# Rescheduled start of the hymba layer: first-unit load and rounding, key/value evacuation, and the timing of the token norm, tables and attention steps

A Trainium2 kernel in Tile, reviewed for correctness before it was run.

## The reference

~~~python
import math
import jax, jax.numpy as jnp
from jax import lax
import numpy as np
D_MODEL = 2048
BATCH = 1
SEQ = 256
DEPTH = 1
MIX_WIDTH = D_MODEL
HEAD_DIM = 128
ATTN_WIDTH = MIX_WIDTH // 2
ATTN_HEADS = ATTN_WIDTH // HEAD_DIM
KV_HEADS = 2
GQA_GROUP = ATTN_HEADS // KV_HEADS
WINDOW = 128
ATTN_BLOCK = 128
ROPE_THETA = 10000.0
GLA_WIDTH = MIX_WIDTH - ATTN_WIDTH
GLA_HEADS = 4
GLA_KEY_WIDTH = GLA_WIDTH // 2
GLA_DK = GLA_KEY_WIDTH // GLA_HEADS
GLA_DV = GLA_WIDTH // GLA_HEADS
GLA_DECAY_RANK = 16
GLA_GATE_NORMALIZER = 16.0
GLA_CHUNK = 64
D_FF = 5632
CONV_WIDTH = 3
NORM_EPS = 1e-6
IN_WIDTHS = (ATTN_WIDTH,
             KV_HEADS * HEAD_DIM,
             KV_HEADS * HEAD_DIM,
             GLA_KEY_WIDTH,
             GLA_KEY_WIDTH,
             GLA_WIDTH,
             GLA_WIDTH,
             GLA_DECAY_RANK,
             GLA_DECAY_RANK)
IN_TOTAL = sum(IN_WIDTHS)
kernel_name = "hymba_style_swa_gla_convffn_encoder"
def rms_norm(x, g):
    xf = x.astype(jnp.float32)
    y = xf * lax.rsqrt(jnp.mean(xf * xf, axis=-1, keepdims=True) + NORM_EPS)
    return (y * g.astype(jnp.float32)).astype(x.dtype)
def rope(x, pos):
    half = x.shape[-1] // 2
    inv = 1.0 / (ROPE_THETA ** (jnp.arange(half, dtype=jnp.float32) / half))
    ang = pos.astype(jnp.float32)[:, None] * inv[None, :]
    cos = jnp.cos(ang)[:, None, :]
    sin = jnp.sin(ang)[:, None, :]
    xf = x.astype(jnp.float32)
    x1, x2 = xf[..., :half], xf[..., half:]
    return jnp.concatenate([x1 * cos - x2 * sin, x2 * cos + x1 * sin], axis=-1).astype(x.dtype)
def window_attention(q, k, v, sink):
    B, T, HQ, D = q.shape
    nb = T // ATTN_BLOCK
    qb = q.reshape(B, nb, ATTN_BLOCK, KV_HEADS, GQA_GROUP, D)
    pad = ((0, 0), (ATTN_BLOCK, ATTN_BLOCK), (0, 0), (0, 0))
    kb = jnp.pad(k, pad).reshape(B, nb + 2, ATTN_BLOCK, KV_HEADS, D)
    vb = jnp.pad(v, pad).reshape(B, nb + 2, ATTN_BLOCK, KV_HEADS, D)
    kw = jnp.concatenate([kb[:, :-2], kb[:, 1:-1], kb[:, 2:]], axis=2)
    vw = jnp.concatenate([vb[:, :-2], vb[:, 1:-1], vb[:, 2:]], axis=2)
    s = jnp.einsum('bnqhgd,bnshd->bhgnqs', qb, kw).astype(jnp.float32) * (D ** -0.5)
    qi = jnp.arange(ATTN_BLOCK)[:, None]
    sj = jnp.arange(3 * ATTN_BLOCK)[None, :]
    rel = sj - ATTN_BLOCK - qi
    kpos = jnp.arange(nb)[:, None, None] * ATTN_BLOCK - ATTN_BLOCK + sj[None]
    mask = (jnp.abs(rel) <= WINDOW)[None] & (kpos >= 0) & (kpos < T)
    s = jnp.where(mask, s, -jnp.inf)
    sk = sink.astype(jnp.float32).reshape(KV_HEADS, GQA_GROUP)[None, :, :, None, None, None]
    m = jnp.maximum(jnp.max(s, axis=-1, keepdims=True), sk)
    p = jnp.exp(s - m)
    p = p / (jnp.sum(p, axis=-1, keepdims=True) + jnp.exp(sk - m))
    o = jnp.einsum('bhgnqs,bnshd->bnqhgd', p.astype(v.dtype), vw)
    return o.reshape(B, T, HQ * D)
def gla_chunked(q, k, v, g, strict):
    B, H, T, DK = q.shape
    DV = v.shape[-1]
    C = GLA_CHUNK
    n = T // C
    q = q.reshape(B, H, n, C, DK)
    k = k.reshape(B, H, n, C, DK)
    g = g.reshape(B, H, n, C, DK)
    v = v.reshape(B, H, n, C, DV)
    b = jnp.cumsum(g, axis=3)
    b_last = b[:, :, :, -1:, :]
    b_ref = b[:, :, :, C // 2:C // 2 + 1, :]
    a = jnp.einsum('bhnid,bhnjd->bhnij', q * jnp.exp(b - b_ref), k * jnp.exp(b_ref - b))
    mask = jnp.tril(jnp.ones((C, C), dtype=bool), -1 if strict else 0)
    a = jnp.where(mask, a, 0.0)
    o_intra = jnp.einsum('bhnij,bhnje->bhnie', a, v)
    q_in = q * jnp.exp(b)
    k_out = k * jnp.exp(b_last - b)
    chunk_decay = jnp.exp(b_last[:, :, :, 0, :])
    def step(state, inp):
        qc, kc, vc, dc = inp
        o = jnp.einsum('bhid,bhde->bhie', qc, state)
        state = state * dc[..., None] + jnp.einsum('bhjd,bhje->bhde', kc, vc)
        return state, o
    s0 = jnp.zeros((B, H, DK, DV), jnp.float32)
    xs = (jnp.moveaxis(q_in, 2, 0), jnp.moveaxis(k_out, 2, 0),
          jnp.moveaxis(v, 2, 0), jnp.moveaxis(chunk_decay, 2, 0))
    _, o_inter = lax.scan(step, s0, xs)
    o_inter = jnp.moveaxis(o_inter, 0, 2)
    return (o_intra + o_inter).reshape(B, H, T, DV)
def bidirectional_gla(q, k, v, lr_f, lr_b, wa2_f, ba_f, wa2_b, ba_b, gate, out_norm_g):
    B, T, _ = q.shape
    f32 = jnp.float32
    def heads(t, d):
        return jnp.transpose(t.astype(f32).reshape(B, T, GLA_HEADS, d), (0, 2, 1, 3))
    qh = heads(q, GLA_DK) * (GLA_DK ** -0.5)
    kh = heads(k, GLA_DK)
    vh = heads(v, GLA_DV)
    g_f = jax.nn.log_sigmoid((lr_f @ wa2_f + ba_f).astype(f32)) / GLA_GATE_NORMALIZER
    g_b = jax.nn.log_sigmoid((lr_b @ wa2_b + ba_b).astype(f32)) / GLA_GATE_NORMALIZER
    gf = heads(g_f, GLA_DK)
    gb = heads(g_b, GLA_DK)
    o_fwd = gla_chunked(qh, kh, vh, gf, strict=False)
    flip = lambda t: jnp.flip(t, axis=2)
    o_bwd = flip(gla_chunked(flip(qh), flip(kh), flip(vh), flip(gb), strict=True))
    o = jnp.transpose(o_fwd + o_bwd, (0, 2, 1, 3)).astype(v.dtype)
    o = rms_norm(o, out_norm_g)
    o = o * jax.nn.silu(gate.reshape(B, T, GLA_HEADS, GLA_DV))
    return o.reshape(B, T, GLA_WIDTH)
def conv_gated_ffn(h, w_up, conv_w, conv_b, w_down):
    u = h @ w_up
    up_ = jnp.pad(u, ((0, 0), (1, 1), (0, 0)))
    u = up_[:, :-2] * conv_w[0] + up_[:, 1:-1] * conv_w[1] + up_[:, 2:] * conv_w[2] + conv_b
    gate, val = jnp.split(u, 2, axis=-1)
    return (jax.nn.silu(gate) * val) @ w_down
def hybrid_layer(x, norm1_g, w_in, q_norm_g, k_norm_g, sink, wa2_f, ba_f, wa2_b, ba_b,
                 gla_out_norm_g, w_out, norm2_g, w_up, conv_w, conv_b, w_down):
    B, T, _ = x.shape
    pos = jnp.arange(T, dtype=jnp.int32)
    h = rms_norm(x, norm1_g)
    proj = h @ w_in
    offsets = []
    acc = 0
    for w in IN_WIDTHS[:-1]:
        acc += w
        offsets.append(acc)
    q_a, k_a, v_a, q_g, k_g, v_g, gate_g, lr_f, lr_b = jnp.split(proj, offsets, axis=-1)
    qa = rope(rms_norm(q_a.reshape(B, T, ATTN_HEADS, HEAD_DIM), q_norm_g), pos)
    ka = rope(rms_norm(k_a.reshape(B, T, KV_HEADS, HEAD_DIM), k_norm_g), pos)
    va = v_a.reshape(B, T, KV_HEADS, HEAD_DIM)
    o_attn = window_attention(qa, ka, va, sink)
    o_gla = bidirectional_gla(q_g, k_g, v_g, lr_f, lr_b, wa2_f, ba_f, wa2_b, ba_b,
                              gate_g, gla_out_norm_g)
    x = x + jnp.concatenate([o_attn, o_gla], axis=-1) @ w_out
    x = x + conv_gated_ffn(rms_norm(x, norm2_g), w_up, conv_w, conv_b, w_down)
    return x
def setup_inputs(seed: int = 0) -> dict:
    key = jax.random.key(seed)
    ks = jax.random.split(key, 20)
    f32 = jnp.float32
    L = DEPTH
    def nrm(k, shape, scale):
        return jax.random.normal(k, shape, f32) * scale
    return {
        "x": nrm(ks[0], (BATCH, SEQ, D_MODEL), 1.0),
        "norm1_g": 1.0 + nrm(ks[1], (L, D_MODEL), 0.02),
        "w_in": nrm(ks[2], (L, D_MODEL, IN_TOTAL), D_MODEL ** -0.5),
        "attn_q_norm_g": 1.0 + nrm(ks[3], (L, HEAD_DIM), 0.02),
        "attn_k_norm_g": 1.0 + nrm(ks[4], (L, HEAD_DIM), 0.02),
        "attn_sink": nrm(ks[5], (L, ATTN_HEADS), 0.5),
        "gla_wa2_fwd": nrm(ks[6], (L, GLA_DECAY_RANK, GLA_KEY_WIDTH), GLA_DECAY_RANK ** -0.5),
        "gla_ba_fwd": nrm(ks[7], (L, GLA_KEY_WIDTH), 0.1),
        "gla_wa2_bwd": nrm(ks[8], (L, GLA_DECAY_RANK, GLA_KEY_WIDTH), GLA_DECAY_RANK ** -0.5),
        "gla_ba_bwd": nrm(ks[9], (L, GLA_KEY_WIDTH), 0.1),
        "gla_out_norm_g": 1.0 + nrm(ks[10], (L, GLA_DV), 0.02),
        "w_out": nrm(ks[11], (L, MIX_WIDTH, D_MODEL), MIX_WIDTH ** -0.5),
        "norm2_g": 1.0 + nrm(ks[12], (L, D_MODEL), 0.02),
        "w_up": nrm(ks[13], (L, D_MODEL, 2 * D_FF), D_MODEL ** -0.5),
        "conv_w": nrm(ks[14], (L, CONV_WIDTH, 2 * D_FF), CONV_WIDTH ** -0.5),
        "conv_b": nrm(ks[15], (L, 2 * D_FF), 0.02),
        "w_down": nrm(ks[16], (L, D_FF, D_MODEL), D_FF ** -0.5),
    }
def reference(x, norm1_g, w_in, attn_q_norm_g, attn_k_norm_g, attn_sink, gla_wa2_fwd,
              gla_ba_fwd, gla_wa2_bwd, gla_ba_bwd, gla_out_norm_g, w_out, norm2_g,
              w_up, conv_w, conv_b, w_down):
    for l in range(DEPTH):
        x = hybrid_layer(x, norm1_g[l], w_in[l], attn_q_norm_g[l], attn_k_norm_g[l],
                         attn_sink[l], gla_wa2_fwd[l], gla_ba_fwd[l], gla_wa2_bwd[l],
                         gla_ba_bwd[l], gla_out_norm_g[l], w_out[l], norm2_g[l],
                         w_up[l], conv_w[l], conv_b[l], w_down[l])
    return x
_drawn_inputs = setup_inputs
def setup_inputs(seed=0):
    import zlib
    import numpy as np
    out = dict(_drawn_inputs(seed))
    spreads = {}
    factors = {'norm1_g': 3.018,
     'attn_q_norm_g': 8.0,
     'attn_k_norm_g': 8.0,
     'attn_sink': 8.0,
     'gla_ba_fwd': 4.279,
     'gla_ba_bwd': 4.352,
     'gla_out_norm_g': 6.323,
     'norm2_g': 4.137,
     'conv_b': 4.122}
    for name, (base, spread) in spreads.items():
        noise = np.random.default_rng([zlib.crc32(name.encode()), seed]).standard_normal(out[name].shape)
        drawn = base * np.exp(spread * noise) if base else spread * noise
        out[name] = __import__('jax').numpy.asarray(drawn.astype(out[name].dtype))
    for name, factor in factors.items():
        out[name] = (out[name] * factor).astype(out[name].dtype)
    return out
~~~

## The kernel before

This version passed the check below.

~~~python
from contextlib import ExitStack
import numpy as np
import concourse.bass as bass
import concourse.tile as tile
from concourse import mybir
from concourse._compat import with_exitstack
F32 = mybir.dt.float32
F32R = mybir.dt.float32r
BF16 = mybir.dt.bfloat16
U32 = mybir.dt.uint32
U16 = mybir.dt.uint16
AF = mybir.ActivationFunctionType
ALU = mybir.AluOpType
AX = mybir.AxisListType
PSUM = bass.MemoryType.PSUM
A = slice(None)
P = 128
T = 256
DM = 2048
NKT = DM // P
HEADS = 8
KVH = 2
GH = 4
DFF = 5632
NFF = DFF // P
EPS = 1e-6
WCOLS = 1024
IN_CHUNKS = [
    ("kv", [(1024, 512)], 512),
    ("qa0", [(0, 512)], 512),
    ("qa1", [(512, 512)], 512),
    ("lk0", [(4608, 32), (2048, 240)], 272),
    ("lk1", [(2288, 272)], 272),
    ("qg", [(1536, 512)], 512),
    ("vg0", [(2560, 512)], 512),
    ("vg1", [(3072, 512)], 512),
    ("gt0", [(3584, 512)], 512),
    ("gt1", [(4096, 512)], 512),
]
def in_units(ci):
    return [1] * 16 if ci == 0 else [3] * 5 + [1] if ci in (3, 4) else [2] * 8
C_COS, C_SIN, C_MASK, C_MF, C_MB = 0, 256, 512, 1024, 1280
C_QG, C_QGS, C_KG, C_KGS = 1536, 1664, 1792, 1920
NCST = 2048
R_ID, R_SINK, R_GN, R_G2, R_CW, R_CB, R_LO = 0, 128, 136, 392, 408, 672, 760
NPRM = 762
@with_exitstack
def tile_hymba_layer(
    ctx: ExitStack,
    tc: tile.TileContext,
    n1: bass.AP,
    xr: bass.AP,
    wi: bass.AP,
    wo: bass.AP,
    wu: bass.AP,
    wd: bass.AP,
    dec: bass.AP,
    cst: bass.AP,
    prm: bass.AP,
    wa: bass.AP,
    out: bass.AP,
):
    nc = tc.nc
    V, S, G, PE = nc.vector, nc.scalar, nc.gpsimd, nc.tensor
    pers = ctx.enter_context(tc.tile_pool(name="pers", bufs=1))
    ar = ctx.enter_context(tc.tile_pool(name="ar", bufs=17))
    wp = ctx.enter_context(tc.tile_pool(name="wp", bufs=3))
    wk = ctx.enter_context(tc.tile_pool(name="wk", bufs=2))
    sm = ctx.enter_context(tc.tile_pool(name="sm", bufs=2))
    pacc = ctx.enter_context(tc.tile_pool(name="pacc", bufs=4, space=PSUM))
    paux = ctx.enter_context(tc.tile_pool(name="paux", bufs=4, space=PSUM))
    def arena(shape, dt, name):
        return ar.tile(shape, dt, name=name, tag="ar")
    def work(shape, dt, name, tag="wk", bufs=None):
        return wk.tile(shape, dt, name=name, tag=tag, bufs=bufs or (4 if tag == "wk" else 2))
    def acc(name):
        return pacc.tile([P, 512], F32, name=name, tag="acc")
    def aux(name):
        return paux.tile([P, 512], F32, name=name, tag="aux")
    def raw(name):
        return wp.tile([P, WCOLS], F32, name=name, tag="raw", bufs=4)
    last = {}
    def weights(flat, first, cols, name):
        r = raw(f"r{name}")
        last["SP"] = nc.sync.dma_start(out=r[:, :cols], in_=flat[first : first + P * cols].rearrange("(p c) -> p c", p=P))
        hi = wp.tile([P, WCOLS], F32R, name=f"h{name}", tag="hi", bufs=4)
        lo = wp.tile([P, WCOLS], F32R, name=f"l{name}", tag="lo")
        with tc.high_priority(offset=1500):
            last["ACT"] = S.activation(hi[:, :cols], r[:, :cols], AF.Copy)
            last["DVE"] = V.tensor_tensor(lo[:, :cols], r[:, :cols], hi[:, :cols].bitcast(F32), ALU.subtract)
        return hi, lo
    def in_order(later, earlier):
        tc.add_manual_dep(
            later.ins, earlier.ins.name, mybir.DependencyInfo(mybir.DependencyClass.NoSync, mybir.DependencyReason.DATA),
            reason="order",
        )
    def after(engine, ins):
        in_order(ins, last[engine])
    def split(hi, lo, src):
        S.activation(hi, src, AF.Copy)
        V.tensor_tensor(lo, src, hi.bitcast(F32), ALU.subtract)
    def product(d, a, b, start=True, stop=True):
        PE.matmul(d, a[0], b[0], start=start, stop=False)
        PE.matmul(d, a[0], b[1], start=False, stop=False)
        PE.matmul(d, a[1], b[0], start=False, stop=stop)
    def both(tiles, *index):
        return [x[index] for x in tiles]
    g1 = pers.tile([P, NKT], F32, name="g1")
    nc.scalar.dma_start(out=g1, in_=n1)
    prm_sb = pers.tile([P, NPRM], F32, name="prm_sb")
    ident = prm_sb[:, R_ID : R_ID + P]
    sink = prm_sb[:, R_SINK : R_SINK + 8]
    gn = prm_sb[:, R_GN : R_GN + 256]
    g2 = prm_sb[:, R_G2 : R_G2 + 16]
    cw = prm_sb[:, R_CW : R_CW + 264].rearrange("p (j n) -> p j n", j=3)
    cb = prm_sb[:, R_CB : R_CB + 88]
    hh, hl = [], []
    for i in range(2):
        hh.append(arena([P, 8, T], F32R, f"hh{i}"))
        hl.append(arena([P, 8, T], F32R, f"hl{i}"))
    def first_weights(kt):
        r = raw(f"ri0{kt}")
        src = wi[kt * P * 768 : (kt + 1) * P * 768].rearrange("(p c) -> p c", p=P)
        for a, b in ((512, 768), (0, 512)) if kt == 0 else ((0, 768),):
            last["SP"] = nc.sync.dma_start(out=r[:, a:b], in_=src[:, a:b])
        hi = wp.tile([P, WCOLS], F32R, name=f"hi0{kt}", tag="hi", bufs=4)
        lo = wp.tile([P, WCOLS], F32R, name=f"li0{kt}", tag="lo")
        w, x, g = r[:, :512], r[:, 512:768], g1[:, kt : kt + 1]
        xh, xl = hh[kt // 8][:, kt % 8], hl[kt // 8][:, kt % 8]
        with tc.high_priority(offset=1500):
            first = S.activation(xh, x, AF.Copy, scale=g)
            last["ACT"] = S.activation(hi[:, :512], w, AF.Copy)
            in_order(last["ACT"], first)
            V.tensor_tensor(lo[:, :512], w, hi[:, :512].bitcast(F32), ALU.subtract)
            last["DVE"] = V.scalar_tensor_tensor(out=xl, in0=x, scalar=g, in1=xh.bitcast(F32), op0=ALU.mult, op1=ALU.subtract)
        return hi, lo
    ones = pers.tile([P, P], F32, name="ones")
    V.memset(ones, 1.0)
    mhalf = pers.tile([P, 32], F32, name="mhalf")
    V.memset(mhalf, -0.5)
    act0 = sm.tile([P, 1], F32, name="act0", tag="act0")
    S.activation(act0, ones[:, 0:1], AF.Exp)
    warm = aux("warm")
    for i in range(9):
        PE.matmul(warm[:, :P], ones, ones, start=True, stop=True)
    ssq1 = pers.tile([P, 2, 4], F32, name="ssq1")
    rstd1 = pers.tile([P, 2], F32, name="rstd1")
    def inv_sqrt(dst, src, mul, add, n):
        t = sm.tile([P, 32], F32, name="isq", tag="isq")
        V.tensor_scalar(t[:, :n], src, mul, add, op0=ALU.mult, op1=ALU.add)
        G.tensor_tensor(dst, t[:, :n], mhalf[:, :n], op=ALU.pow)
    xrows = []
    def load_rows(c):
        if c % 2 == 0:
            xrows.append(arena([P, 2, 1024], F32, f"xq{c}"))
        after("SP", nc.sync.dma_start(out=xrows[c // 2][:, c % 2], in_=xr[c]))
    def token_square(c):
        for t in range(2):
            junk = work([P, 512], BF16, "junkx")
            after("ACT", S.activation(
                junk, xrows[c // 2][:, c % 2, t * 512 : t * 512 + 512], AF.Square, accum_out=ssq1[:, t, c : c + 1]
            ))
    def token_norm():
        s1 = sm.tile([P, 2], F32, name="s1", tag="s1")
        V.tensor_reduce(s1, ssq1, AX.X, ALU.add)
        inv_sqrt(rstd1, s1, 1.0 / DM, EPS, 2)
    cst_sb = arena([P, NCST], F32, "cst_sb")
    dec_sb = arena([P, 4, 384], F32R, "dec_sb")
    wa_sb = arena([P, 1024], F32, "wa_sb")
    def load_consts():
        after("SP", nc.sync.dma_start(out=prm_sb, in_=prm))
    def load_tables(i):
        sl = slice(i * 1024, i * 1024 + 1024)
        after("SP", nc.sync.dma_start(out=cst_sb[:, sl], in_=cst[:, sl]))
    def load_decay(i):
        r = raw(f"dec{i}")
        nc.sync.dma_start(out=r[:, :768], in_=dec[i])
        V.tensor_copy(dec_sb[:, 2 * i : 2 * i + 2].rearrange("p a c -> p (a c)"), r[:, :768])
    def load_wa():
        nc.sync.dma_start(out=wa_sb, in_=wa)
    in_first = [0]
    hooks = {}
    def at(ci, u, fn, *args):
        hooks.setdefault((ci, u), []).append((fn, args))
    def run_hooks(ci, u):
        for fn, args in hooks.get((ci, u), ()):
            fn(*args)
    def project(ci):
        name, _, width = IN_CHUNKS[ci]
        ps = [acc(f"p{name}{t}")[:, :width] for t in range(2)]
        kt = 0
        for u, per in enumerate(in_units(ci)):
            run_hooks(ci, u)
            if ci == 0:
                hi, lo = first_weights(kt)
                in_first[0] += P * 768
            else:
                hi, lo = weights(wi, in_first[0], per * width, f"i{name}{u}")
                in_first[0] += P * per * width
            for k in range(per):
                a, o = kt // 8, kt % 8
                wh, wl = hi[:, k * width : (k + 1) * width], lo[:, k * width : (k + 1) * width]
                for t in range(2):
                    xh = hh[a][:, o, t * P : t * P + P]
                    xl = hl[a][:, o, t * P : t * P + P]
                    PE.matmul(ps[t], xh, wh, start=(kt == 0), stop=False)
                    PE.matmul(ps[t], xh, wl, start=False, stop=False)
                    PE.matmul(ps[t], xl, wh, start=False, stop=(kt == NKT - 1))
                kt += 1
        return ps
    def evac(dst, src, t, func=AF.Copy):
        with tc.high_priority(offset=1500):
            S.activation(dst, src, func, scale=rstd1[:, t : t + 1])
    rope_kg = arena([P, 2, 1024], F32, "rope_kg")
    rope = rope_kg[:, 0].rearrange("p (a b c d) -> p a b c d", a=2, b=2, c=2)
    kg_sb = rope_kg[:, 1].rearrange("p (t c) -> p t c", t=2)
    def rope_tables():
        for r, (a, b) in enumerate(((C_QG, C_QGS), (C_KG, C_KGS))):
            for t in range(2):
                for i, (c, g) in enumerate(((C_COS, a), (C_SIN, b))):
                    after("DVE", V.tensor_tensor(
                        rope[:, r, t, i], cst_sb[:, c + t * P : c + t * P + P], cst_sb[:, g : g + P], ALU.mult
                    ))
    def rotate(src, n, which, t, name):
        a = rope[:, which, t, 0].unsqueeze(1).broadcast_to([P, n, P])
        b = rope[:, which, t, 1].unsqueeze(1)
        r = work([P, 4, P], F32, f"ro{name}")
        s = work([P, 4, P], F32, f"rs{name}")
        V.tensor_tensor(r[:, :n], src, a, ALU.mult)
        V.tensor_tensor(s[:, :n, 0:64], src[:, :, 64:128], b[:, :, 0:64].broadcast_to([P, n, 64]), ALU.mult)
        V.tensor_tensor(s[:, :n, 64:128], src[:, :, 0:64], b[:, :, 64:128].broadcast_to([P, n, 64]), ALU.mult)
        V.tensor_tensor(r[:, :n], r[:, :n], s[:, :n], ALU.add)
        return r
    def head_ssq(src, n, dst, name):
        sq = work([P, 4, P], F32, f"sq{name}")
        V.tensor_tensor(sq[:, :n], src, src, ALU.mult)
        V.tensor_reduce(dst, sq[:, :n], AX.X, ALU.add)
    kv_gq = arena([P, 2, 2, 512], F32, "kv_gq")
    kv_sb, gq_sb = kv_gq[:, 0], kv_gq[:, 1]
    qa_sb = arena([P, 2, 2, 512], F32, "qa_sb")
    kvr = arena([P, 4, 2, T], F32R, "kvr")
    kT, vv = (kvr[:, 0], kvr[:, 1]), (kvr[:, 2], kvr[:, 3])
    qT = [arena([P, HEADS, T], F32R, f"qT{i}") for i in range(2)]
    rsq = pers.tile([P, 2, HEADS], F32, name="rsq")
    oah = arena([P, HEADS, T], F32R, "oah")
    oal = arena([P, HEADS, T], F32R, "oal")
    def keys():
        rot = []
        for t in range(2):
            k = kv_sb[:, t, 0:256].rearrange("p (h d) -> p h d", h=KVH)
            ss = sm.tile([P, KVH], F32, name="ssk", tag="ssk")
            rk = sm.tile([P, KVH], F32, name="rk", tag="rk")
            head_ssq(k, KVH, ss, f"k{t}")
            inv_sqrt(rk, ss, 1.0 / P, EPS, KVH)
            r = rotate(k, KVH, 1, t, f"k{t}")
            for h in range(KVH):
                V.tensor_scalar(r[:, h], r[:, h], rk[:, h : h + 1], None, op0=ALU.mult)
            rot.append(r)
        yield
        pt = aux("ptk")
        ptv = pt.rearrange("p (h s) -> p h s", h=KVH)
        for t in range(2):
            for h in range(KVH):
                PE.transpose(ptv[:, h, t * P : t * P + P], rot[t][:, h], ident)
        split(*kT, ptv)
        split(*vv, kv_sb[:, :, 256:512])
    def queries(g):
        rot = []
        for t in range(2):
            q = qa_sb[:, g, t].rearrange("p (h d) -> p h d", h=4)
            ss = sm.tile([P, 4], F32, name="ssq", tag="ssq")
            head_ssq(q, 4, ss, f"q{g}{t}")
            inv_sqrt(rsq[:, t, 4 * g : 4 * g + 4], ss, 1.0, P * EPS, 4)
            rot.append(rotate(q, 4, 0, t, f"q{g}{t}"))
        yield
        for t in range(2):
            pt = aux(f"ptq{g}{t}")
            for h in range(4):
                PE.transpose(pt[:, h * P : h * P + P], rot[t][:, h], ident)
            split(*both(qT, A, slice(4 * g, 4 * g + 4), slice(t * P, t * P + P)), pt.rearrange("p (h s) -> p h s", h=4))
    pair_ps = {}
    def attend(h):
        kv = h // 4
        pss = aux(f"pss{h}")
        sc = work([P, 2, T], F32, f"sc{h}", "sc", 3)
        m = sm.tile([P, 8], F32, name="m", tag="m", bufs=3)
        for t in range(2):
            product(pss[:, t * T : t * T + T], both(qT, A, h, slice(t * P, t * P + P)), both(kT, A, kv))
        for t in range(2):
            V.tensor_tensor_reduce(
                sc[:, t], pss[:, t * T : t * T + T], cst_sb[:, C_MASK + t * T : C_MASK + t * T + T],
                rsq[:, t, h : h + 1], sink[:, h : h + 1], ALU.add, ALU.max, m[:, t : t + 1],
            )
        V.tensor_scalar(m[:, 2:4], m[:, 0:2], -1.0, None, op0=ALU.mult)
        for t in range(2):
            S.activation(sc[:, t], sc[:, t], AF.Exp, bias=m[:, 2 + t : 3 + t], accum_out=m[:, 4 + t : 5 + t])
        S.activation(m[:, 6:8], m[:, 0:2], AF.Exp, bias=sink[:, h : h + 1], scale=-1.0)
        V.tensor_tensor(m[:, 4:6], m[:, 4:6], m[:, 6:8], ALU.add)
        V.reciprocal(m[:, 6:8], m[:, 4:6])
        for t in range(2):
            V.tensor_scalar(sc[:, t], sc[:, t], m[:, 6 + t : 7 + t], None, op0=ALU.mult)
        yield
        pp = aux(f"pp{h}")
        for t in range(2):
            for k in range(2):
                PE.transpose(pp[:, k * T + t * P : k * T + t * P + P], sc[:, t, k * P : k * P + P], ident)
        pT = work([P, 2, 2, T], F32R, f"pT{h}", "pT")
        split(pT[:, 0], pT[:, 1], pp.rearrange("p (k s) -> p k s", k=2))
        yield
        if h % 2 == 0:
            pair_ps[0] = aux(f"po{h}")
        po = pair_ps[0]
        for k in range(2):
            product(
                po[:, (h % 2) * T : (h % 2) * T + T], both(vv, A, k, slice(kv * P, kv * P + P)),
                (pT[:, 0, k], pT[:, 1, k]), start=(k == 0), stop=(k == 1),
            )
        if h % 2 == 1:
            split(oah[:, h - 1 : h + 1], oal[:, h - 1 : h + 1], po.rearrange("p (k s) -> p k s", k=2))
    lr_sb = pers.tile([P, 2, P], F32, name="lr_sb")
    V.memset(lr_sb[:, :, 96:P], 1.0)
    gkT = arena([P, 2, GH, T], F32, "gkT")
    gh = arena([P, 2, 1024], F32R, "gh")
    gl = arena([P, 2, 1024], F32R, "gl")
    vg = arena([P, 2, 1024], F32, "vg")
    ogh = arena([P, HEADS, T], F32R, "ogh")
    ogl = arena([P, HEADS, T], F32R, "ogl")
    sg = arena([P, 2, 1024], F32, "sg")
    atr = [arena([P, GH, 4, P], F32R, f"atr{i}") for i in range(2)]
    vgr = [arena([P, 2, 1024], F32R, f"vgr{i}") for i in range(2)]
    o_sb = arena([P, GH, 2, T], F32, "o_sb")
    def gates():
        pl = aux("pl")
        for t in range(2):
            PE.transpose(pl[:, t * P : t * P + P], lr_sb[:, t], ident)
        lrr = work([P, 2, T], F32R, "lrr")
        war = arena([P, 2, 1024], F32R, "war")
        for i, (x, src) in enumerate(((lrr, pl[:, :T]), (war, wa_sb))):
            S.activation(x[:, 0], src, AF.Copy)
            V.scalar_tensor_tensor(
                out=x[:, 1], in0=x[:, 0].bitcast(F32), scalar=prm_sb[:, R_LO + i : R_LO + i + 1], in1=src, op0=ALU.mult, op1=ALU.add
            )
        yield
        mn = arena([P, 4, 512], F32, "mn")
        na = arena([P, 4, 512], F32, "na")
        for t in range(2):
            for d in range(2):
                pz = aux(f"pz{t}{d}")
                PE.matmul(pz, lrr[:, 1, t * P : t * P + P], war[:, 1, d * 512 : d * 512 + 512], start=True, stop=True)
                m, n = mn[:, 2 * t + d], na[:, 2 * t + d]
                V.tensor_scalar(m, pz, 0.0, None, op0=ALU.min)
                V.scalar_tensor_tensor(out=n, in0=m, scalar=2.0, in1=pz, op0=ALU.mult, op1=ALU.subtract)
                S.activation(n, n, AF.Exp)
        S.activation(na, na, AF.Ln, bias=ones[:, 0:1])
        for t in range(2):
            m, n = mn[:, 2 * t : 2 * t + 2], na[:, 2 * t : 2 * t + 2]
            V.tensor_tensor(m, m, n, ALU.subtract)
            h = gh[:, t].rearrange("p (d c) -> p d c", d=2)
            S.activation(h, m, AF.Copy)
            V.tensor_tensor(gl[:, t].rearrange("p (d c) -> p d c", d=2), m, h.bitcast(F32), ALU.subtract)
    def gla_keys():
        yield
        for i in range(2):
            pk = aux(f"pk{i}")
            for j in range(2):
                for t in range(2):
                    hd = 2 * i + j
                    PE.transpose(pk[:, j * T + t * P : j * T + t * P + P], kg_sb[:, t, hd * P : hd * P + P], ident)
            S.activation(gkT[:, 0, 2 * i : 2 * i + 2].rearrange("p h s -> p (h s)"), pk, AF.Copy)
    def gla_queries():
        yield
        for t in range(2):
            q = gq_sb[:, t].rearrange("p (h d) -> p h d", h=GH)
            pq = aux(f"pgq{t}")
            for h in range(GH):
                PE.transpose(pq[:, h * P : h * P + P], q[:, h], ident)
            S.activation(
                gkT[:, 1, :, t * P : t * P + P], pq.rearrange("p (h s) -> p h s", h=GH), AF.Copy, scale=float(P) ** -0.5
            )
    PARTS = (
        (((0, 0, 128, 192, 1.0), (192, 1, 320, 192, 1.0), (256, 0, 0, 128, -1.0)),
         ((0, 0, 128, 64, 1.0), (64, 1, 192, 320, 1.0), (256, 0, 0, 128, -1.0))),
        (((0, 1, 128, 192, 1.0), (192, 0, 320, 192, 1.0), (256, 1, 0, 128, -1.0)),
         ((0, 1, 128, 64, 1.0), (64, 0, 192, 320, 1.0), (256, 1, 0, 128, -1.0))),
    )
    def scaled(h, t, es):
        for d in range(2):
            pe = aux(f"pe{h}{d}{t}")
            for j, src in enumerate((gh, gl)):
                PE.matmul(
                    pe[:, :384], src[:, t, d * 512 + h * P : d * 512 + h * P + P], dec_sb[:, 2 * d + t],
                    start=(j == 0), stop=(j == 1),
                )
            for at, role, to, n, sign in PARTS[d][t]:
                e = es[:, role, t].rearrange("p a s -> p (a s)")
                S.activation(e[:, to : to + n], pe[:, at : at + n], AF.Exp, scale=sign)
        for role in range(2):
            e = es[:, role, t]
            V.tensor_tensor(e, e, gkT[:, role, h, t * P : t * P + P].unsqueeze(1).broadcast_to([P, 4, P]), ALU.mult)
    def mix(h):
        es = arena([P, 2, 2, 4, P], F32, f"es{h}")
        scaled(h, 0, es)
        yield
        scaled(h, 1, es)
        yield
        def blk(role, t, what):
            return es[:, role, t, (0, 1 + t, 2 - t, 3)[what]]
        p1 = aux(f"p1{h}")
        p2 = aux(f"p2{h}")
        for s in range(2):
            for t in range(2):
                lv = 2 if s == t else 1
                PE.matmul(p1[:, (2 * s + t) * P : (2 * s + t + 1) * P], blk(0, s, lv), blk(1, t, lv), start=True, stop=True)
        for f in range(2):
            for t in range(2):
                PE.matmul(p2[:, (2 * f + t) * P : (2 * f + t + 1) * P], blk(0, t, 3 * f), blk(1, t, 3 - 3 * f), start=True, stop=True)
        at = work([P, 4, P], F32, f"at{h}", "sc", 3)
        S.activation(at.rearrange("p a s -> p (a s)"), p1, AF.Copy)
        diag = at[:, 0::3]
        for f, c in enumerate((C_MF, C_MB)):
            V.copy_predicated(
                diag, cst_sb[:, c : c + 256].bitcast(U32).rearrange("p (a s) -> p a s", a=2),
                p2[:, 2 * f * P : (2 * f + 2) * P].rearrange("p (a s) -> p a s", a=2),
            )
        split(atr[0][:, h], atr[1][:, h], at)
    def retrieve(h):
        po = aux(f"pog{h}")
        for t in range(2):
            for s in range(2):
                product(
                    po[:, t * T : t * T + T], both(atr, A, h, 2 * s + t), both(vgr, A, s, slice(h * T, h * T + T)),
                    start=(s == 0), stop=(s == 1),
                )
        o = o_sb[:, h]
        S.activation(o.rearrange("p t e -> p (t e)"), po, AF.Copy)
        ss = sm.tile([P, 2], F32, name="sso", tag="sso", bufs=4)
        rs = sm.tile([P, 2], F32, name="rso", tag="rso", bufs=4)
        for t in range(2):
            junk = work([P, T], BF16, "junko")
            S.activation(junk, o[:, t], AF.Square, accum_out=ss[:, t : t + 1])
        inv_sqrt(rs, ss, 1.0 / T, EPS, 2)
        yield
        for t in range(2):
            V.scalar_tensor_tensor(
                out=o[:, t], in0=o[:, t], scalar=rs[:, t : t + 1], in1=sg[:, t, h * T : h * T + T], op0=ALU.mult, op1=ALU.mult
            )
        yield
        pt = aux(f"pto{h}")
        for t in range(2):
            for e in range(2):
                PE.transpose(pt[:, e * T + t * P : e * T + t * P + P], o[:, t, e * P : e * P + P], ident)
        split(ogh[:, 2 * h : 2 * h + 2], ogl[:, 2 * h : 2 * h + 2], pt.rearrange("p (k s) -> p k s", k=2))
    def store(ci, ps):
        for t in range(2):
            if ci >= 8:
                c = ci - 8
                d = sg[:, t, c * 512 : c * 512 + 512]
                evac(d, ps[t], t, AF.Silu)
                dv = d.rearrange("p (h e) -> p h e", h=2)
                V.tensor_tensor(dv, dv, gn.unsqueeze(1).broadcast_to([P, 2, 256]), ALU.mult)
            elif ci == 3:
                evac(
                    lr_sb[:, t, 0:96].rearrange("p (a r) -> p a r", a=3), ps[t][:, 0:32].unsqueeze(1).broadcast_to([P, 3, 32]), t
                )
                evac(kg_sb[:, t, 0:240], ps[t][:, 32:272], t)
            else:
                evac(
                    (kv_sb[:, t], qa_sb[:, 0, t], qa_sb[:, 1, t], None, kg_sb[:, t, 240:512],
                     gq_sb[:, t], vg[:, t, 0:512], vg[:, t, 512:1024])[ci], ps[t], t,
                )
            if ci in (6, 7):
                sl = slice((ci - 6) * 512, (ci - 5) * 512)
                split(vgr[0][:, t, sl], vgr[1][:, t, sl], vg[:, t, sl])
    running = {}
    def go(*names):
        for name in names:
            if name not in running:
                fn = {"A": attend, "Q": queries, "M": mix, "R": retrieve}.get(name[0])
                running[name] = fn(int(name[1])) if fn else {"k": keys, "g": gates, "gk": gla_keys, "gq": gla_queries}[name]()
            next(running[name], None)
    for c, u in enumerate((6, 9, 12, 15)):
        at(0, u, load_rows, c)
    at(1, 2, load_tables, 0)
    at(1, 4, load_tables, 1)
    at(1, 6, load_consts)
    for c in range(4):
        at(1, c + 2, token_square, c)
    at(1, 6, token_norm)
    at(1, 7, rope_tables)
    at(2, 0, go, "k")
    at(2, 1, go, "k")
    at(2, 2, load_decay, 0)
    at(2, 4, load_decay, 1)
    at(2, 6, load_wa)
    plan = {
        (2, 0): "Q0", (2, 2): "Q0", (2, 3): "A0", (2, 4): "A1", (2, 5): "A0 A2", (2, 6): "A1 A0", (2, 7): "A3 A2",
        (3, 0): "A1 Q1", (3, 1): "A2 A3", (3, 3): "A3 Q1", (3, 4): "A4", (3, 5): "A5",
        (4, 0): "g A4", (4, 1): "g A6", (4, 2): "A4 A5", (4, 3): "A7", (4, 4): "A5 A6", (4, 5): "gk",
        (5, 0): "gk A7 A6", (5, 2): "A7 gq",
        (6, 0): "gq", (6, 1): "M0", (6, 2): "M0", (6, 3): "M1", (6, 4): "M0", (6, 5): "M1", (6, 6): "M2", (6, 7): "M1",
        (7, 0): "M2", (7, 1): "M3", (7, 2): "M2", (7, 3): "M3", (7, 5): "M3", (7, 6): "R0", (7, 7): "R1",
        (8, 1): "R2", (8, 2): "R3",
        (9, 1): "R0", (9, 2): "R0 R1", (9, 3): "R1", (10, 1): "R2 R3", (10, 2): "R2", (10, 3): "R3",
    }
    for (ci, u), names in plan.items():
        at(ci, u, go, *names.split())
    first_ps = project(0)
    at(1, 7, store, 0, first_ps)
    for ci in range(1, len(IN_CHUNKS)):
        store(ci, project(ci))
    x1 = [arena([P, 2, 2, 512], F32, f"x1{i}") for i in range(2)]
    xs = [arena([P, 4, 2, T], F32R, f"xs{i}") for i in range(4)]
    ssq2 = pers.tile([P, 2, 4], F32, name="ssq2")
    first = 0
    for c in range(4):
        xres = raw(f"xres{c}")
        nc.sync.dma_start(out=xres[:, :1024], in_=xr[c])
        ps = [acc(f"po{c}{t}") for t in range(2)]
        for u in range(NKT // 2):
            if c == 0:
                run_hooks(10, u)
            hi, lo = weights(wo, first, 1024, f"o{c}{u}")
            first += P * 1024
            for k in range(2):
                kt = 2 * u + k
                sh, sl = (oah, oal) if kt < 8 else (ogh, ogl)
                for t in range(2):
                    a = sh[:, kt % 8, t * P : t * P + P]
                    b = sl[:, kt % 8, t * P : t * P + P]
                    wh, wl = hi[:, k * 512 : k * 512 + 512], lo[:, k * 512 : k * 512 + 512]
                    PE.matmul(ps[t], a, wh, start=(kt == 0), stop=False)
                    PE.matmul(ps[t], a, wl, start=False, stop=False)
                    PE.matmul(ps[t], b, wh, start=False, stop=(kt == NKT - 1))
        x1c = x1[c // 2][:, c % 2]
        for t in range(2):
            V.tensor_tensor(x1c[:, t], ps[t], xres[:, t * 512 : t * 512 + 512], ALU.add)
            junk = work([P, 512], BF16, "junk2")
            S.activation(junk, x1c[:, t], AF.Square, accum_out=ssq2[:, t, c : c + 1])
        for i in range(2):
            pt = aux(f"ptx{c}{i}")
            for j in range(2):
                for t in range(2):
                    n = (2 * i + j) * P
                    PE.transpose(pt[:, j * T + t * P : j * T + t * P + P], x1c[:, t, n : n + P], ident)
            for j in range(2):
                n = 4 * c + 2 * i + j
                h = xs[n // 4][:, n % 4, 0]
                S.activation(h, pt[:, j * T : j * T + T], AF.Copy, scale=g2[:, n : n + 1])
                V.scalar_tensor_tensor(
                    out=xs[n // 4][:, n % 4, 1], in0=pt[:, j * T : j * T + T], scalar=g2[:, n : n + 1],
                    in1=h.bitcast(F32), op0=ALU.mult, op1=ALU.subtract,
                )
    s2 = pers.tile([P, 2], F32, name="s2")
    rstd2 = pers.tile([P, 2], F32, name="rstd2")
    V.tensor_reduce(s2, ssq2, AX.X, ALU.add)
    inv_sqrt(rstd2, s2, 1.0 / DM, EPS, 2)
    gts = [arena([P, 2, 4, T], F32R, f"g{i}") for i in range(NFF // 4)]
    planes, turned = {}, {}
    def up(ch):
        ps = [acc(f"pu{ch}{t}") for t in range(2)]
        for u in range(NKT // 2):
            hi, lo = weights(wu, ch * DM * 512 + u * P * 1024, 1024, f"u{ch}_{u}")
            behind(8 * ch + u)
            for k in range(2):
                kt = 2 * u + k
                wh, wl = hi[:, k * 512 : k * 512 + 512], lo[:, k * 512 : k * 512 + 512]
                for t in range(2):
                    a = xs[kt // 4][:, kt % 4, 0, t * P : t * P + P]
                    b = xs[kt // 4][:, kt % 4, 1, t * P : t * P + P]
                    PE.matmul(ps[t], a, wh, start=(kt == 0), stop=False)
                    PE.matmul(ps[t], a, wl, start=False, stop=False)
                    PE.matmul(ps[t], b, wh, start=False, stop=(kt == NKT - 1))
        planes[ch] = []
        for t in range(2):
            us = work([P, 512], F32, f"us{ch}{t}", "wk", 4)
            pl = work([P, 2, 512], U16, f"pl{ch}{t}", "wk", 4)
            with tc.high_priority(offset=1500):
                S.activation(us, ps[t], AF.Copy, scale=rstd2[:, t : t + 1])
            V.tensor_copy(pl, us.bitcast(U16).rearrange("p (n h) -> p h n", h=2))
            planes[ch].append(pl)
    def turn(ch, t):
        if t == 0:
            turned[ch] = work([P, 2, 4, T], U16, f"uT{ch}", "pT")
        after("ACT", nc.scalar.dma_start_transpose(
            turned[ch].rearrange("p h j s -> p (h j) s")[:, :, t * P : t * P + P], planes[ch][t].rearrange("p h n -> p (h n)")
        ))
    def behind(unit):
        ch, u = unit // 8 - 1, unit % 8
        if u in (4, 5) and 0 <= ch < NFF // 2:
            turn(ch, u - 4)
        if u == 2 and 0 <= ch - 1 < NFF // 2:
            convolve(ch - 1)
    def convolve(ch):
        cs = []
        for half in range(2):
            v = work([P, 2, T], F32, f"v{ch}{half}", "sc", 3)
            after("DVE", V.tensor_copy(
                v.rearrange("p j s -> p (j s)").bitcast(U16).rearrange("p (n h) -> p h n", h=2),
                turned[ch][:, :, 2 * half : 2 * half + 2].rearrange("p h j s -> p h (j s)"),
            ))
            c = work([P, 2, T], F32, f"c{ch}{half}", "sc", 3)
            for j in range(2):
                n = half * NFF + 2 * ch + j
                S.activation(c[:, j], v[:, j], AF.Identity, bias=cb[:, n : n + 1], scale=cw[:, 1, n : n + 1])
                V.scalar_tensor_tensor(
                    out=c[:, j, 1:T], in0=v[:, j, 0 : T - 1], scalar=cw[:, 0, n : n + 1], in1=c[:, j, 1:T], op0=ALU.mult, op1=ALU.add
                )
                V.scalar_tensor_tensor(
                    out=c[:, j, 0 : T - 1], in0=v[:, j, 1:T], scalar=cw[:, 2, n : n + 1], in1=c[:, j, 0 : T - 1], op0=ALU.mult, op1=ALU.add
                )
            cs.append(c)
        S.activation(cs[0], cs[0], AF.Silu)
        V.tensor_tensor(cs[1], cs[0], cs[1], ALU.mult)
        f = 2 * ch
        gt = gts[f // 4]
        split(gt[:, 0, f % 4 : f % 4 + 2], gt[:, 1, f % 4 : f % 4 + 2], cs[1])
    for ch in range(NFF // 2):
        up(ch)
    first = 0
    for c in range(4):
        ps = [acc(f"pd{c}{t}") for t in range(2)]
        for u in range(NFF // 2):
            hi, lo = weights(wd, first, 1024, f"d{c}{u}")
            if c == 0:
                behind(4 * NFF + u)
            first += P * 1024
            order = [(k, t) for k in range(2) for t in range(2)]
            if u == NFF // 2 - 1:
                order.sort(key=lambda o: o[1])
            for k, t in order:
                kt = 2 * u + k
                gt = gts[kt // 4]
                a = gt[:, 0, kt % 4, t * P : t * P + P]
                b = gt[:, 1, kt % 4, t * P : t * P + P]
                wh, wl = hi[:, k * 512 : k * 512 + 512], lo[:, k * 512 : k * 512 + 512]
                PE.matmul(ps[t], a, wh, start=(kt == 0), stop=False)
                PE.matmul(ps[t], a, wl, start=False, stop=False)
                PE.matmul(ps[t], b, wh, start=False, stop=(kt == NFF - 1))
        x1c = x1[c // 2][:, c % 2]
        for t in range(2):
            pieces = 2 if (c, t) == (3, 1) else 1
            w = 512 // pieces
            for i in range(pieces):
                sl = slice(i * w, i * w + w)
                V.tensor_tensor(x1c[:, t, sl], ps[t][:, sl], x1c[:, t, sl], ALU.add)
                q = nc.scalar if i == 0 and pieces == 2 else nc.sync
                q.dma_start(out=out[t * P : t * P + P, c * 512 + i * w : c * 512 + i * w + w], in_=x1c[:, t, sl])
def _constants():
    half = P // 2
    inv = (1.0 / (np.float32(10000.0) ** (np.arange(half, dtype=np.float32) / np.float32(half)))).astype(np.float32)
    ang = (np.arange(T, dtype=np.float32)[:, None] * inv[None]).astype(np.float32)
    cos, sin = np.cos(ang).astype(np.float32), np.sin(ang).astype(np.float32)
    cos = np.concatenate([cos, cos], 1).reshape(2, P, P).transpose(1, 0, 2).reshape(P, 256)
    sin = np.concatenate([-sin, sin], 1).reshape(2, P, P).transpose(1, 0, 2).reshape(P, 256)
    q = np.arange(T)
    mask = np.where(np.abs(q[:, None] - q[None]) <= 128, 0.0, -1e30).astype(np.float32)
    mask = mask.reshape(2, P, T).transpose(1, 0, 2).reshape(P, 512)
    i = np.arange(P)
    s, t = i[:, None], i[None]
    same = (s // 64) == (t // 64)
    mf = np.tile((same & (s <= t)).astype(np.float32), (1, 2))
    mb = np.tile((same & (s > t)).astype(np.float32), (1, 2))
    r, c = i[:, None], i[None]
    o = (c // 64) * 64
    cum = ((r >= o) & (r <= c)).astype(np.float32)
    cumx = ((r >= o) & (r < c)).astype(np.float32)
    f3 = cum - ((r >= o) & (r <= o + 32))
    b3 = cumx - ((r >= o) & (r < o + 31))
    suf_f = (r > c).astype(np.float32)
    pre_f = (r <= c).astype(np.float32)
    suf_b = (r >= c).astype(np.float32)
    pre_b = (r < c).astype(np.float32)
    odd = c >= 64
    even_r = r < 64
    k2 = np.where(odd, (pre_b.astype(bool) & ~even_r), (suf_f.astype(bool) & even_r))
    q2 = np.where(odd, (pre_f.astype(bool) & ~even_r), (suf_b.astype(bool) & even_r))
    banks = [
        [suf_f, k2[:, :64], q2[:, 64:], f3], [k2[:, :64], q2[:, 64:], pre_f, f3],
        [suf_b, q2[:, :64], k2[:, 64:], b3], [q2[:, :64], k2[:, 64:], pre_b, b3],
    ]
    dec = np.stack([np.concatenate(b, 1) for b in banks], 1).astype(np.float32) / np.float32(16.0)
    dec = dec.reshape(P, 2, 768).transpose(1, 0, 2)
    return [np.ascontiguousarray(a, np.float32) for a in (cos, sin, mask, mf, mb, dec)]
def _units(w, sizes):
    n, k, parts = w.shape[1], 0, []
    for per in sizes:
        parts.append(w[k : k + per * P].reshape(per, P, n).transpose(1, 0, 2).reshape(-1))
        k += per * P
    return np.concatenate(parts)
def kernel(**inputs):
    import concourse.bacc as bacc
    from concourse.bass_utils import run_bass_kernel_spmd
    a = {n: np.asarray(v) for n, v in inputs.items()}
    x = a["x"][0]
    xt = x.T
    xr = x.reshape(2, P, 4, 512).transpose(2, 1, 0, 3).reshape(4, P, 1024)
    w = a["w_in"][0]
    wi = np.concatenate([
        _units(np.concatenate([w[:, f : f + n] for f, n in parts] + ([xt] if ci == 0 else []), 1), in_units(ci))
        for ci, (_, parts, _) in enumerate(IN_CHUNKS)
    ])
    w = a["w_out"][0]
    wo = np.concatenate([_units(w[:, c * 512 : c * 512 + 512], [2] * (NKT // 2)) for c in range(4)])
    w = a["w_up"][0]
    w = w.reshape(DM, 2, NFF // 2, 2 * P).transpose(2, 0, 1, 3).reshape(NFF // 2, DM, 512)
    wu = np.concatenate([_units(w[c], [2] * (NKT // 2)) for c in range(NFF // 2)])
    w = a["w_down"][0]
    wd = np.concatenate([_units(w[:, c * 512 : c * 512 + 512], [2] * (NFF // 2)) for c in range(4)])
    cos, sin, mask, mf, mb, dec = _constants()
    def rows(v):
        return np.broadcast_to(v[None], (P, v.shape[0]))
    swap = np.r_[64:128, 0:64]
    qg, kg = a["attn_q_norm_g"][0], a["attn_k_norm_g"][0]
    cst = np.concatenate([cos, sin, mask, mf, mb, rows(qg), rows(qg[swap]), rows(kg), rows(kg[swap])], 1)
    cwt = a["conv_w"][0].reshape(3, 2 * NFF, P).transpose(2, 0, 1).reshape(P, 264)
    lows = np.zeros((P, 2), np.float32)
    lows[32:64, 0] = lows[64:96, 1] = lows[97, 1] = -1.0
    prm = np.concatenate([
        np.eye(P, dtype=np.float32), rows(a["attn_sink"][0]), rows(a["gla_out_norm_g"][0]),
        a["norm2_g"][0].reshape(NKT, P).T,
        cwt, a["conv_b"][0].reshape(2 * NFF, P).T, lows,
    ], 1)
    wa = np.zeros((P, 1024), np.float32)
    for r in (0, 32, 64):
        wa[r : r + 16, :512] = a["gla_wa2_fwd"][0]
        wa[r + 16 : r + 32, 512:] = a["gla_wa2_bwd"][0]
    wa[96:98, :512] = a["gla_ba_fwd"][0]
    wa[96:98, 512:] = a["gla_ba_bwd"][0]
    nc = bacc.Bacc("TRN2", target_bir_lowering=False, num_devices=1)
    arrays, args = {}, []
    for name, v in (("n1", a["norm1_g"][0].reshape(NKT, P).T), ("xr", xr), ("wi", wi), ("wo", wo), ("wu", wu), ("wd", wd),
                    ("dec", dec), ("cst", cst), ("prm", prm), ("wa", wa)):
        v = np.ascontiguousarray(v)
        arrays[f"in_{name}_dram"] = v
        args.append(nc.dram_tensor(f"in_{name}_dram", v.shape, mybir.dt.from_np(v.dtype), kind="ExternalInput").ap())
    args.append(nc.dram_tensor("out_0_dram", (T, DM), F32, kind="ExternalOutput").ap())
    with tile.TileContext(nc, schedule_with_timeline_sim=True) as tc:
        tile_hymba_layer(tc, *args)
    r = run_bass_kernel_spmd(nc, [arrays], core_ids=[0])
    return r.results[0]["out_0_dram"].reshape(1, T, DM)
~~~

## The change

The change shortens the start of the kernel by keeping row, table and decay loads out of the way of the first weight units. The key/value chunk is now evacuated raw early in chunk 1, which frees its PSUM accumulators. It is scaled in place by the token norm once that is known. The norm, the rope tables and the attention steps move later to match, and the first activation rounding goes to VectorE so that ScalarE can start on the weights at once.

~~~diff
--- before.py
+++ after.py
@@ -120,18 +120,19 @@
         hl.append(arena([P, 8, T], F32R, f"hl{i}"))
     def first_weights(kt):
         r = raw(f"ri0{kt}")
         src = wi[kt * P * 768 : (kt + 1) * P * 768].rearrange("(p c) -> p c", p=P)
-        for a, b in ((512, 768), (0, 512)) if kt == 0 else ((0, 768),):
-            last["SP"] = nc.sync.dma_start(out=r[:, a:b], in_=src[:, a:b])
+        last["SP"] = nc.sync.dma_start(out=r[:, :768], in_=src)
         hi = wp.tile([P, WCOLS], F32R, name=f"hi0{kt}", tag="hi", bufs=4)
         lo = wp.tile([P, WCOLS], F32R, name=f"li0{kt}", tag="lo")
         w, x, g = r[:, :512], r[:, 512:768], g1[:, kt : kt + 1]
         xh, xl = hh[kt // 8][:, kt % 8], hl[kt // 8][:, kt % 8]
         with tc.high_priority(offset=1500):
-            first = S.activation(xh, x, AF.Copy, scale=g)
+            if kt == 0:
+                V.tensor_scalar(xh, x, g, None, op0=ALU.mult)
+            else:
+                S.activation(xh, x, AF.Copy, scale=g)
             last["ACT"] = S.activation(hi[:, :512], w, AF.Copy)
-            in_order(last["ACT"], first)
             V.tensor_tensor(lo[:, :512], w, hi[:, :512].bitcast(F32), ALU.subtract)
             last["DVE"] = V.scalar_tensor_tensor(out=xl, in0=x, scalar=g, in1=xh.bitcast(F32), op0=ALU.mult, op1=ALU.subtract)
         return hi, lo
     ones = pers.tile([P, P], F32, name="ones")
@@ -207,8 +208,15 @@
                     PE.matmul(ps[t], xh, wl, start=False, stop=False)
                     PE.matmul(ps[t], xl, wh, start=False, stop=(kt == NKT - 1))
                 kt += 1
         return ps
+    def kv_raw(ps):
+        for t in range(2):
+            with tc.high_priority(offset=1500):
+                S.activation(kv_sb[:, t], ps[t], AF.Copy)
+    def kv_scale():
+        for t in range(2):
+            S.activation(kv_sb[:, t], kv_sb[:, t], AF.Copy, scale=rstd1[:, t : t + 1])
     def evac(dst, src, t, func=AF.Copy):
         with tc.high_priority(offset=1500):
             S.activation(dst, src, func, scale=rstd1[:, t : t + 1])
     rope_kg = arena([P, 2, 1024], F32, "rope_kg")
@@ -464,9 +472,9 @@
                 )
                 evac(kg_sb[:, t, 0:240], ps[t][:, 32:272], t)
             else:
                 evac(
-                    (kv_sb[:, t], qa_sb[:, 0, t], qa_sb[:, 1, t], None, kg_sb[:, t, 240:512],
+                    (None, qa_sb[:, 0, t], qa_sb[:, 1, t], None, kg_sb[:, t, 240:512],
                      gq_sb[:, t], vg[:, t, 0:512], vg[:, t, 512:1024])[ci], ps[t], t,
                 )
             if ci in (6, 7):
                 sl = slice((ci - 6) * 512, (ci - 5) * 512)
@@ -477,36 +485,36 @@
             if name not in running:
                 fn = {"A": attend, "Q": queries, "M": mix, "R": retrieve}.get(name[0])
                 running[name] = fn(int(name[1])) if fn else {"k": keys, "g": gates, "gk": gla_keys, "gq": gla_queries}[name]()
             next(running[name], None)
-    for c, u in enumerate((6, 9, 12, 15)):
-        at(0, u, load_rows, c)
-    at(1, 2, load_tables, 0)
-    at(1, 4, load_tables, 1)
-    at(1, 6, load_consts)
     for c in range(4):
-        at(1, c + 2, token_square, c)
-    at(1, 6, token_norm)
-    at(1, 7, rope_tables)
-    at(2, 0, go, "k")
-    at(2, 1, go, "k")
-    at(2, 2, load_decay, 0)
-    at(2, 4, load_decay, 1)
-    at(2, 6, load_wa)
+        at(1, c + 4, load_rows, c)
+        at(1, c + 5, token_square, c) if c < 3 else at(2, 0, token_square, c)
+    at(2, 1, token_norm)
+    at(2, 2, kv_scale)
+    at(2, 1, load_tables, 0)
+    at(2, 2, load_tables, 1)
+    at(2, 3, load_consts)
+    at(2, 4, rope_tables)
+    at(2, 4, go, "k")
+    at(2, 5, go, "k")
+    at(3, 2, load_wa)
+    at(4, 1, load_decay, 0)
+    at(4, 3, load_decay, 1)
     plan = {
-        (2, 0): "Q0", (2, 2): "Q0", (2, 3): "A0", (2, 4): "A1", (2, 5): "A0 A2", (2, 6): "A1 A0", (2, 7): "A3 A2",
-        (3, 0): "A1 Q1", (3, 1): "A2 A3", (3, 3): "A3 Q1", (3, 4): "A4", (3, 5): "A5",
-        (4, 0): "g A4", (4, 1): "g A6", (4, 2): "A4 A5", (4, 3): "A7", (4, 4): "A5 A6", (4, 5): "gk",
-        (5, 0): "gk A7 A6", (5, 2): "A7 gq",
+        (2, 4): "Q0", (2, 6): "Q0", (2, 7): "A0", (3, 0): "A1", (3, 1): "A0 A2", (3, 2): "A1 A0",
+        (3, 3): "A3 A2", (3, 4): "A1 Q1", (3, 5): "A2 A3", (4, 0): "g", (4, 1): "g A3 Q1", (4, 2): "A4",
+        (4, 3): "A5", (4, 4): "A4", (4, 5): "A6 gk", (5, 0): "gk A4 A5", (5, 1): "A7", (5, 2): "A5 A6 gq",
+        (5, 4): "A7 A6", (5, 6): "A7",
         (6, 0): "gq", (6, 1): "M0", (6, 2): "M0", (6, 3): "M1", (6, 4): "M0", (6, 5): "M1", (6, 6): "M2", (6, 7): "M1",
         (7, 0): "M2", (7, 1): "M3", (7, 2): "M2", (7, 3): "M3", (7, 5): "M3", (7, 6): "R0", (7, 7): "R1",
         (8, 1): "R2", (8, 2): "R3",
         (9, 1): "R0", (9, 2): "R0 R1", (9, 3): "R1", (10, 1): "R2 R3", (10, 2): "R2", (10, 3): "R3",
     }
     for (ci, u), names in plan.items():
         at(ci, u, go, *names.split())
     first_ps = project(0)
-    at(1, 7, store, 0, first_ps)
+    at(1, 2, kv_raw, first_ps)
     for ci in range(1, len(IN_CHUNKS)):
         store(ci, project(ci))
     x1 = [arena([P, 2, 2, 512], F32, f"x1{i}") for i in range(2)]
     xs = [arena([P, 4, 2, T], F32R, f"xs{i}") for i in range(4)]
~~~

## The check

The check is the build for the chip, then a run in the instruction-level simulator with its race detector on. The run must end, and the outputs must be finite and agree with the reference within bounds. The ways it can end:

A. it passes
B. a data race: two accesses to the same memory (SBUF, PSUM or DRAM) that nothing orders, a PSUM bank conflict among them
C. a semaphore race: a wait that different increments can meet, or an increment or clear that is not ordered with a wait and can change what the wait sees
D. deadlock or hang: instructions wait on each other for ever, whether the build finds the cycle, the simulator stops, or the run times out
E. NaN or inf turns up in an output or on the way
F. wrong values: finite, but they differ from the reference by more than the check allows
G. a read of memory that was never written or still holds another tile's data, or an access out of bounds
H. the build refuses the kernel: no space, an operand or instruction that the hardware rules do not allow, or a check of the builder such as low-precision accumulation
I. the chip stops the program with an error

## The review, before the run

**Trace order of the projection loop.** `project(ci)` runs the hooks `(ci, u)` at the head of each unit. `store(ci, project(ci))` then emits the evacuation, before any hook of chunk `ci + 1`. The emitted order is therefore hooks (1,0) to (1,7), `store(1)`, then hooks (2,0), (2,1) and so on. Tile derives its dependencies from this order.

**`rstd1` (least trust).**
- Its only writer is `inv_sqrt(rstd1, s1, ...)` inside `token_norm`. No memset precedes it; `rstd1 = pers.tile([P, 2], F32, name="rstd1")` only declares it.
- Before the change, `at(1, 6, token_norm)` put that write ahead of both `at(1, 7, store, 0, first_ps)` and `store(1)`. Now it is `at(2, 1, token_norm)`, and the last square sum is at (2,0).
- The chunk 0 reader was handled by `kv_raw` at (1,2) and `kv_scale` at (2,2), after the norm.
- The chunk 1 reader was not. `store(1)` still reaches `evac(... qa_sb[:, 0, t] ...)`, which emits `S.activation(dst, src, func, scale=rstd1[:, t : t + 1])`.
- Both of those reads, for t = 0 and 1, precede the first write. No read-after-write edge can exist. Tile sees a read with no producer, and the later `pow` becomes a write after a read. No wait can repair this.
- `high_priority(offset=1500)` pulls the read still earlier.
- The tile is persistent and has its own slot, so the bytes were never written and the simulator holds NaN there. If the read is let through, NaN scales `qa_sb[:, 0]`, which `queries(0)` consumes at (2,4), and heads 0 to 3 become NaN.
- Chunks 2 and later are stored after (2,7), so they are safe.

**Key/value path.** `kv_raw` frees the two accumulators at (1,2). `acc` has four buffers and chunk 2 needs two, so this fits. `kv_scale` runs in place at (2,2), after the norm, and `keys` first reads at (2,4). Safe.

**`first_weights`.** One 768-column DMA covers both halves that are read. For kt = 0, VectorE writes `xh` as F32R, and `xl` is computed as x·g − `xh`, so the residual matches whichever engine rounded. Dropping `in_order` removes only a scheduling edge. Safe.

**Constants.**
- Tables load at (2,1) and (2,2), and `rope_tables` runs at (2,4).
- `prm` loads at (2,3). `ident` is first used at (2,5) and `sink` at (2,7).
- `wa` loads at (3,2), before `g` at (4,0).
- The decay banks load at (4,1) and (4,3), before `M0` at (6,1).

Safe.

**Arena, 17 slots.** The peak is at `gl` in the second step of `gates`. Live tiles are hh/hl (4), kv_gq, cst, rope_kg, kvr, qT (2), oah, oal, dec, mn, na, gh and gl, which makes 17. `qa_sb` is done after `Q1` step 1 at (3,4); `wa_sb` and `war` are done too. It fits exactly, as before.

**Work tiles.** In `wk`, `k` then `Q0` at (2,4) hold two rotated key tiles and two query tiles while one more `s` tile waits. The key transposes at (2,5) need no `wk` slot and free two. The old plan had the same pattern at (2,0) and (2,1). `sc` holds at most three and `pT` at most two over the new plan.

**PSUM `aux`, 4 buffers.** `po2` stays open from (3,5) to (4,1) across `pl` and four `pz` tiles. Those free as they are read, so three free slots suffice.

**Attention plan.** Each A0 to A7 gets three steps, and each even head's last step precedes its odd partner's. `Q1` finishes at (4,1), before `A4` at (4,2). `kvr` and `qT` are written before use.

The remaining doubt is how the unwritten read surfaces. It may be reported as an unwritten read, show up as NaN downstream, or stop the slot allocator at build, since a slot is given at first write and that write follows the reader.

Chances: A 3%, B 2%, C 1%, D 7%, E 20%, F 2%, G 58%, H 6%, I 1%.

Forecast: G

## The result

The version read memory that it had not written, or went out of bounds.

~~~text
RuntimeError: Attempt to read data for sbuf tensor rstd1_100 (id: 16) accessed memory that's uninitialized
~~~

## The repair

A later version passed the same check. Against the failing version:

~~~diff
--- before.py
+++ after.py
@@ -515,7 +515,11 @@
     first_ps = project(0)
     at(1, 2, kv_raw, first_ps)
     for ci in range(1, len(IN_CHUNKS)):
-        store(ci, project(ci))
+        ps = project(ci)
+        if ci == 1:
+            at(2, 2, store, ci, ps)
+        else:
+            store(ci, ps)
     x1 = [arena([P, 2, 2, 512], F32, f"x1{i}") for i in range(2)]
     xs = [arena([P, 4, 2, T], F32R, f"xs{i}") for i in range(4)]
     ssq2 = pers.tile([P, 2, 4], F32, name="ssq2")
~~~

## Why

**The fault.** `rstd1` is declared by `rstd1 = pers.tile([P, 2], F32, name="rstd1")` and has one writer, the `inv_sqrt(rstd1, s1, 1.0 / DM, EPS, 2)` call inside `token_norm`. The change moved that writer from `at(1, 6, token_norm)` to `at(2, 1, token_norm)`. It did not move every reader with it.

**The order of events.** `project(ci)` runs the hooks of its own chunk, one list per unit. The failing loop was `store(ci, project(ci))`, so the code is emitted in this order:

1. `project(1)` runs hooks (1,0) to (1,7). These evacuate the key/value chunk raw at (1,2) and load rows from (1,4), but they no longer run the norm.
2. `store(1, ...)` calls `evac` for t = 0 and t = 1 into `qa_sb[:, 0, t]`. Each call emits `S.activation(dst, src, func, scale=rstd1[:, t : t + 1])`.
3. `project(2)` runs hook (2,0) with the last `token_square`, and then hook (2,1) with `token_norm`, the first write of `rstd1`.

Steps 2 and 3 are reversed with respect to the data. Dependencies are taken from code order, so the two reads of step 2 have no producer to wait for. The later write can only be ordered after them. The simulator then meets a read of bytes that nothing has written, and reports "Attempt to read data for sbuf tensor rstd1_100 (id: 16) accessed memory that's uninitialized".

**Why these two reads.** They are the only reads of `rstd1` emitted before its write. `kv_raw` uses no scale. `kv_scale` is at (2,2), after the norm at (2,1). The stores of chunk 2 and later follow hook (2,7). The message does not say which of the two reads was caught.

**The repair.** For `ci == 1` it calls `at(2, 2, store, ci, ps)` instead of storing at once. The hook is registered after `project(1)` and before `project(2)`, so it runs at (2,2), one unit after `token_norm`. The two evacuations now follow the write in code order, and a true read-after-write dependency exists. This is a cure, because the scale is the computed norm.

The delay also fits its neighbours:
- The consumer of `qa_sb[:, 0]` is `queries(0)`, whose first step is at (2,4), so the data is still ready in time.
- The chunk 1 accumulators are held until (2,2). Chunk 2 can use the other two of the four `acc` buffers, because `kv_raw` released them at (1,2).

The `else` branch keeps the old behaviour for every other chunk. Filling `rstd1` with a constant at the start would quiet the checker, but the evacuation would still not use the norm (not run).

**What has nothing to do with it.** The repair leaves alone the single DMA in `first_weights`, the VectorE rounding for `kt == 0`, the dropped `in_order`, `kv_raw`, `kv_scale`, the later loads and the new attention plan. With all of them in place, the repaired version passed.

**Not settled.** The run stopped at the first bad read, so it does not show what values the failing version would have produced.

## On a chip

By the code, yes: nothing orders the norm before the two ScalarE reads, so a chip would scale `qa_sb[:, 0]` by whatever bytes lay in that slot. The size of the harm depends on those bytes: `queries` normalises each head again, which nearly cancels an ordinary positive per-token factor, but a zero, negative or NaN factor would spoil heads 0 to 3. No chip run is shown, and this rests on the code alone.

## The review in hindsight

The review named the fault and chose the right letter. The deciding step was to write out the emission order: "The emitted order is therefore hooks (1,0) to (1,7), `store(1)`, then hooks (2,0), (2,1) and so on." It then listed every reader of `rstd1` against the moved writer, and found that the one for chunk 1 had not been handled: "The chunk 1 reader was not."

It also saw that no wait could help, because a read emitted before its only write has no producer. It closed the other suspicions, such as `kv_scale`, the constants, the accumulators and the step counts, with places in the plan. The passing repair, which changes only when chunk 1 is stored, bears that out.

The doubt it kept was about how the unwritten read would surface: as a direct report, as NaN downstream, or as a stop in the build. The run answered with the direct report. The argument for the fault shows no flaw. One side count is off: the arena peak is not at `gl`. In code order `M3` at (7,1) asks for an 18th tile (hh/hl, cst, dec, gkT, gh, gl, oah, oal, atr, vg, vgr and the `es` of `M2` hold 17), and it must wait for `M2` to finish at (7,2). The change leaves that part of the plan as it was, so the verdict is not touched.

## What to carry to other kernels

When a producer is moved later in a schedule of hooks, list every reader of its result and write the emission order out with the hook indices, including code that runs between the hook lists, such as a store at the end of a chunk. A framework that takes dependencies from code order cannot protect a read that is emitted before the first write. Handling one early reader, as `kv_raw` and `kv_scale` did for chunk 0, says nothing about the next chunk's reader.
